# A change to a kernel

A Trainium2 kernel in Tile for eight cores. Each change is traced through the code before it is run; then its result is given, and at the end why.

## The inputs

From the reference program:

~~~python
D_MODEL = 2048
BATCH = 1
SEQ = 256
DEPTH = 1
D_CONV = 512
N_CONV_GROUPS = 4
D_ATT = 1024
N_HEADS = 8
HEAD_DIM = 128
D_CFM = 512
N_CFM_GROUPS = 4
D_MIX = D_CONV + D_ATT + D_CFM
D_IN = 3 * D_CONV + 3 * D_ATT + 2 * D_CFM
SHORT_CONV_W = 3
CFM_CONV_W = 31
MOBA_BLOCK = 256
MOBA_TOPK = 3
Q_CHUNK = 64
N_GROUPS = 4
EXPERTS_PER_GROUP = 8
N_EXPERTS = N_GROUPS * EXPERTS_PER_GROUP
TOPK_IN_GROUP = 2
D_EXPERT = 512
ROW_BLOCK = 128
EPS = 1e-6
NEG = -1e30
kernel_name = 'hymba_parallel_conv_moba_conformer_hmoe'
_drawn_inputs = setup_float32
def setup_float32(seed: int = 0) -> dict:
    key = jax.random.key(0)
    ks = jax.random.split(key, 20)
    L, D = DEPTH, D_MODEL
    def nrm(k, shape, scale):
        return jax.random.normal(k, shape, jnp.float32) * scale
    return {
        'x': nrm(ks[0], (BATCH, SEQ, D), 1.0),
        'norm1_g': 1.0 + nrm(ks[1], (L, D), 0.01),
        'w_in': nrm(ks[2], (L, D, D_IN), D ** -0.5),
        'conv_a_w': nrm(ks[3], (L, SHORT_CONV_W, D_CONV), SHORT_CONV_W ** -0.5),
        'conv_c_w': nrm(ks[4], (L, CFM_CONV_W, D_CFM), CFM_CONV_W ** -0.5),
        'conv_c_b': nrm(ks[5], (L, D_CFM), 0.01),
        'ln_c_g': 1.0 + nrm(ks[6], (L, D_CFM), 0.01),
        'ln_c_b': nrm(ks[7], (L, D_CFM), 0.01),
        'w_out': nrm(ks[8], (L, D_MIX, D), D_MIX ** -0.5),
        'norm2_g': 1.0 + nrm(ks[9], (L, D), 0.01),
        'router_g_w': nrm(ks[10], (L, D, N_GROUPS), D ** -0.5),
        'router_g_b': nrm(ks[11], (L, N_GROUPS), 0.01),
        'router_e_w': nrm(ks[12], (L, D, N_EXPERTS), D ** -0.5),
        'router_e_b': nrm(ks[13], (L, N_EXPERTS), 0.01),
        'w_gate': nrm(ks[14], (L, N_EXPERTS, D, D_EXPERT), D ** -0.5),
        'w_up': nrm(ks[15], (L, N_EXPERTS, D, D_EXPERT), D ** -0.5),
        'w_down': nrm(ks[16], (L, N_EXPERTS, D_EXPERT, D), D_EXPERT ** -0.5),
        'final_g': 1.0 + nrm(ks[17], (D,), 0.01),
    }
def setup_float32(seed=0):
    import zlib
    import numpy as np
    out = dict(_drawn_inputs(seed))
    spreads = {}
    factors = {'norm1_g': 2.909,
     'conv_c_b': 3.441,
     'ln_c_g': 14.004,
     'ln_c_b': 49.054,
     'norm2_g': 3.218,
     'router_g_b': 8.883,
     'router_e_b': 19.693,
     'final_g': 180.779}
    for name, (base, spread) in spreads.items():
        noise = np.random.default_rng([zlib.crc32(name.encode()), seed]).standard_normal(out[name].shape)
        drawn = base * np.exp(spread * noise) if base else spread * noise
        out[name] = __import__('jax').numpy.asarray(drawn.astype(out[name].dtype))
    for name, factor in factors.items():
        out[name] = (out[name] * factor).astype(out[name].dtype)
    return out
def setup_inputs():
    return {k: jnp.asarray(v).astype(jnp.bfloat16) for k, v in setup_float32(0).items()}
~~~

## The kernel

This version passes the check below. Parts that the changes do not touch are left out, as marked.

~~~python
import ml_dtypes
import numpy as np
import concourse.bass as bass
from concourse import mybir
from concourse.libnrt import PhysicalAddress, get_dma_mask_from_physical, logical_to_physical_core_id
BF = mybir.dt.bfloat16
F16 = mybir.dt.float16
F32 = mybir.dt.float32
ALU = mybir.AluOpType
ACTF = mybir.ActivationFunctionType
AX = mybir.AxisListType
AXES = ("core_a", "core_b", "hbm")
EPS = 1e-6
C = 64
C0 = 64
NE = 4
NB = 3
def input_shard_spec():
    return {
        "conv_a_w": (None, None, AXES),
        "conv_c_w": (None, None, AXES),
        "conv_c_b": (None, AXES),
        "ln_c_g": (None, AXES),
        "ln_c_b": (None, AXES),
        "w_out": (None, None, AXES),
        "router_g_w": (None, AXES, None),
        "router_e_w": (None, AXES, None),
        "w_gate": (None, AXES, None, None),
        "w_up": (None, AXES, None, None),
        "w_down": (None, AXES, None, None),
    }
def _core_of_rank(arm, rank):
    phys = logical_to_physical_core_id(arm.logical - arm.logical % 8 + rank, arm.node_id_4)
    return PhysicalAddress.from_phys(phys), get_dma_mask_from_physical(arm.pa.phys, phys)
def _consts(nc):
    p = np.arange(128)
    ident = (p[:, None] == p[None, :]).astype(np.float32)
# ... lines 38 to 47 left out
    own = np.zeros((8, 128, 2, 32), np.float32)
# ... lines 49 to 52 left out
    own = own.reshape(8 * 128, 64).astype(ml_dtypes.bfloat16)
    slope = np.zeros((8, 128, 1), np.float32)
    for r in range(8):
        slope[r] = 2.0 ** (-(r + 1))
# ... lines 57 to 60 left out
        nc.inline_tensor(own, name="ktab_own"),
        nc.inline_tensor(slope.reshape(1024, 1), name="ktab_slope"),
    )
def kernel(tc, ins, outs):
    nc = tc.nc
    out = outs[0][0]
    tab_i, tab_b, tab_f, tab_own, tab_slope = _consts(nc)
    sy, act, dve, pool_e, pe = nc.sync, nc.scalar, nc.vector, nc.gpsimd, nc.tensor
    stream = []
    def load(out_ap, in_ap, depth=5):
        i = sy.dma_start(out=out_ap, in_=in_ap)
        if len(stream) >= depth:
            tc.add_manual_dep(
                i.ins,
                stream[-depth].ins.name,
                mybir.DependencyInfo(mybir.DependencyClass.Sync, mybir.DependencyReason.DATA),
                reason="stream depth",
            )
        stream.append(i)
# ... lines 80 to 82 left out
    ):
        st_lg = cst.tile([128, 2, 37], F32, name="lg")
        xn_all = cst.tile([128, 2, 8, 256], BF, name="xn_all")
        identb = cst.tile([128, 128], BF, name="identb")
        tabb = cst.tile([128, 128 + 64 + 2 * C], BF, name="tabb")
        tabf = cst.tile([128, 256], F32, name="tabf")
        own = cst.tile([128, 2, 32], BF, name="own")
        slope = cst.tile([128, 1], F32, name="slope")
        gT2 = cst.tile([128, 16], F32, name="gT2")
        rbias = cst.tile([128, 36], BF, name="rbias")
        tri, sel, iota, iota_all = tabb[:, 0:128], tabb[:, 128:192], tabb[:, 192 : 192 + C], tabb[:, 192 + C : 192 + 2 * C]
        identf, grpf = tabf[:, 0:128], tabf[:, 128:256]
        gf = cst.tile([128, 512], BF, name="gf")
        onesb = cst.tile([128, 128], BF, name="onesb")
        onesf = cst.tile([128, 128], F32, name="onesf")
        act.dma_start(out=identb[:], in_=tab_i[:])
        x_sb = wp.tile([128, 2, 2048], BF, name="x_sb", tag="Xg0")
        xv = ins["x"][0].rearrange("(c p) d -> p c d", p=128)
        for q in range(4):
            load(x_sb[:, :, 512 * q : 512 * q + 512], xv[:, :, 512 * q : 512 * q + 512])
        pid_sp = sy.partition_id()
        pid_dve = dve.partition_id()
        pid_pool = pool_e.partition_id()
        epst = cst.tile([128, 1], F32, name="epst")
        act.preload_act_table_set("natural_log_exp_and_others")
        pool_e.memset(epst[:], EPS)
        pool_e.memset(onesb[:], 1.0)
        def rsqrt(dst, src, scale, part=slice(0, 128)):
            act.activation(dst, src, ACTF.Ln, bias=epst[part], scale=scale)
            act.activation(dst, dst, ACTF.Exp, scale=-0.5)
        pool_e.memset(onesf[:], 1.0)
        def load_expert(e, slot):
            gs = ins["w_gate"][0, e].rearrange("(p k) f -> p k f", p=128)
            us = ins["w_up"][0, e].rearrange("(p k) f -> p k f", p=128)
            ds_ = ins["w_down"][0, e].rearrange("(k p) f -> p k f", p=128)
            gt, dt_ = [], []
            for q in range(4):
                g = wp.tile([128, 4, 2, 512], BF, name="wgu", tag=f"{slot}g{q}")
                gt.append(g)
                for s in range(2):
                    k0 = 4 * q + 2 * s
                    load(g[:, 2 * s : 2 * s + 2, 0, :], gs[:, k0 : k0 + 2])
                    load(g[:, 2 * s : 2 * s + 2, 1, :], us[:, k0 : k0 + 2])
            for q in range(4):
                d = wp.tile([128, 4, 512], BF, name="wd", tag=f"{slot}d{q}")
                dt_.append(d)
                for s in range(2):
                    if e == 3 and q == 3:
                        load(d[:, :, 256 * s : 256 * s + 256], ds_[:, :, 512 * q + 256 * s : 512 * q + 256 * s + 256])
                    else:
                        load(d[:, 2 * s : 2 * s + 2], ds_[:, 2 * s : 2 * s + 2, 512 * q : 512 * q + 512])
            return gt, dt_
        with tc.sbuf_pool(name="pa", bufs=1) as pa, tc.psum_pool(name="psd", bufs=1) as pd, tc.psum_pool(name="psa", bufs=7) as psp:
            def bank():
                return psp.tile([128, 512], F32, name="bk", tag="bk")
            def bankb():
                return psp.tile([128, 1024], BF, name="bkb", tag="bk")
            ln_src = pa.tile([1, 512], F32, name="ln_src")
            ln_dst = pa.tile([8, 512], F32, name="ln_dst")
            ac_src = pa.tile([128, 2, 256], BF, name="ac_src")
            ac_dst = pa.tile([128, 8, 2, 256], BF, name="ac_dst")
            yb_src = pa.tile([128, 256], F16, name="yb_src")
            yb_dst = pa.tile([128, 8, 256], F16, name="yb_dst")
            st_src = pa.tile([128, 2, 37], F32, name="st_src")
            st_dst = pa.tile([128, 8, 2, 37], F32, name="st_dst")
            xn_src = pa.tile([128, 2, 256], BF, name="xn_src")
            cc_ctx = tc.collective(
                replica_groups=[list(range(8))],
                shared_outs=[ln_dst[:], ac_dst[:], yb_dst[:], st_dst[:], xn_all[:]],
                sems=6,
            )
            cc = cc_ctx.__enter__()
            s_ln, s_ya, s_yb, s_st, s_xn, s_yc = cc.sems
            gv = pa.tile([16, 128], BF, name="gv")
            act.dma_start(out=gv[:], in_=ins["norm1_g"][0].rearrange("(k p) -> k p", p=128))
            win = ins["w_in"][0].rearrange("(k p) c -> p k c", p=128)
            w12 = wp.tile([128, 16, 256], BF, name="w12", tag="Xg3")
            wq = wp.tile([128, 16, 128], BF, name="wq", tag="Xd0")
            wk = wp.tile([128, 16, 128], BF, name="wk", tag="Xd1")
            wv = wp.tile([128, 16, 128], BF, name="wv", tag="Xd2")
            wb = wp.tile([128, 16, 64], BF, name="wb", tag="Xd3")
            for dst, off, wid in (
                (w12[:, :, 0:64], 512, 64),
                (w12[:, :, 64:128], 4608, 64),
                (w12[:, :, 128:192], 1024, 64),
                (w12[:, :, 192:256], 5120, 64),
                (wq[:], 1536, 128),
                (wk[:], 2560, 128),
                (wv[:], 3584, 128),
                (wb[:], 0, 64),
            ):
                if off == 1536:
                    sy.dma_start(out=tabf[:], in_=tab_f[:])
                    sy.dma_start(out=slope[:], in_=tab_slope[bass.ds(pid_sp * 128, 128), :])
                if off == 3584:
                    sy.dma_start(out=tabb[:], in_=tab_b[:])
                    sy.dma_start(out=own[:], in_=tab_own[bass.ds(pid_sp * 128, 128), :].rearrange("p (c m) -> p c m", c=2))
                    for j in range(4):
                        sy.dma_start(out=gf[32 * j : 32 * j + 32], in_=ins["final_g"][512 * j : 512 * j + 512].rearrange("(o f) -> o f", o=1).to_broadcast([32, 512]))
                for h in range(2):
                    load(dst[:, 8 * h : 8 * h + 8], win[:, 8 * h : 8 * h + 8, bass.ds(pid_sp * wid + off, wid)])
            cw = pa.tile([31, 128], BF, name="cw")
# ... lines 185 to 187 left out
            cvec = pa.tile([128, 3], BF, name="cvec")
# ... lines 189 to 191 left out
            rw = pa.tile([128, 2, 36], BF, name="rw")
# ... lines 193 to 196 left out
            g2l = pa.tile([128, 18], BF, name="g2l")
# ... lines 198 to 200 left out
            )
            pool_e.dma_start(out=g2l[:, 2:18], in_=ins["norm2_g"][0].rearrange("(p k) -> p k", p=128))
            gT = pa.tile([128, 16], F32, name="gT")
            cwT = pa.tile([128, 31], F32, name="cwT")
            cvf = pa.tile([128, 5], F32, name="cvf")
            R = pa.tile([128, 256], F32, name="R")
            hi = wp.tile([128, 16, 256], BF, name="hi", tag="Xg1")
            lo = wp.tile([128, 16, 256], BF, name="lo", tag="Xg2")
            scr = wp.tile([128, 2048], BF, name="scr", tag="Bd3")
            scr2 = wp.tile([128, 2048], BF, name="scr2", tag="Bd2")
            bias = pa.tile([128, 2, 256], F32, name="bias")
            g2f = pa.tile([128, 2], F32, name="g2f")
            rwg = pa.tile([128, 2, 36], F32, name="rwg")
            xl = pa.tile([128, 2, 256], BF, name="xl")
            xl_flat = xl[:].rearrange("p a b -> p (a b)")
            wac = pa.tile([128, 8, 256], BF, name="wac")
            wyb = pa.tile([128, 8, 256], BF, name="wyb")
# ... lines 218 to 223 left out
            def fpa(name, w=256):
                return pa.tile([128, w], F32, name=name)
            ms = tc.manual_schedule(engines={mybir.EngineType.PE, mybir.EngineType.Activation, mybir.EngineType.DVE, mybir.EngineType.Pool})
            ms.__enter__()
            cbuf = wp.tile([128, 4, 256], F32, name="cbuf", tag="Bd1")
            zbuf = wp.tile([128, 1024], F32, name="zbuf", tag="Bd0")
            zp, dr = zbuf[:, 0:286], zbuf[:, 512:768]
            pT = pa.tile([128, 2, 256], F32, name="pT")
# ... lines 232 to 244 left out
            dps = pd.tile([128, 512], F32, name="dps")
            def warm(n):
                for _ in range(n):
                    pe.matmul(dps[:, 0:128], onesb[:], onesb[:], start=True, stop=True)
            def warm512(n):
                for _ in range(n):
                    pe.matmul(dps[:], onesb[:], xl_flat, start=True, stop=True)
            warm(20)
            gps = bankb()
            pe.transpose(gps[:, 0:16], gv[:], identb[0:16, 0:16])
            dve.tensor_copy(gT[:], gps[:, 0:16])
            p1 = bank()
            def xpose(k):
                xt = bankb()
                for c in range(2):
                    pe.transpose(xt[:, c * 128 : c * 128 + 128], x_sb[:, c, 128 * k : 128 * k + 128], identb[:])
                act.activation(hi[:, k], xt[:, 0:256], ACTF.Copy, scale=gT[:, k : k + 1])
                dve.scalar_tensor_tensor(lo[:, k], xt[:, 0:256], gT[:, k : k + 1], hi[:, k], ALU.mult, ALU.subtract)
            def pstep(ps, w, k, mcols=128):
                pe.matmul(ps[0:mcols, 0:256], w[:, k], hi[:, k], start=(k == 0), stop=False)
                pe.matmul(ps[0:mcols, 0:256], w[:, k], lo[:, k], start=False, stop=(k == 15))
            LAG = 12
            for k in range(16 + LAG):
                if k < 16:
                    xpose(k)
                if k >= LAG:
                    pstep(p1, w12[:, :, 0:128], k - LAG)
            ss = pa.tile([128, 2], F32, name="ss")
            rstd = pa.tile([128, 2], F32, name="rstd")
            rstdq = pa.tile([128, 2], F32, name="rstdq")
            act.activation(scr[:], x_sb[:, 0], ACTF.Square, accum_out=ss[:, 0:1])
            dve.scalar_tensor_tensor(scr2[:], x_sb[:, 1], 1.0, x_sb[:, 1], ALU.mult, ALU.mult, accum_out=ss[:, 1:2])
            rsqrt(rstd[:], ss[:], 1.0 / 2048)
            for c in range(2):
                dve.tensor_scalar(dr[:, 128 * c : 128 * c + 128], identf, rstd[:, c : c + 1], None, ALU.mult)
            dve.tensor_scalar(rstdq[:], rstd[:], 128.0**-0.5, None, ALU.mult)
            dve.tensor_copy(xl[:], x_sb[:, :, bass.ds(pid_dve * 256, 256)])
            p2 = bank()
            for k in range(12):
                pstep(p2, w12[:, :, 128:256], k)
            rps = bank()
            pe.matmul(rps[:, 0:256], onesf[:], dr, start=True, stop=True)
            act.copy(R[:], rps[:, 0:256])
            for k in range(12, 16):
                pstep(p2, w12[:, :, 128:256], k)
            cps = bankb()
            pe.transpose(cps[:, 0:31], cw[:], identb[0:31, 0:31])
            act.copy(cwT[:], cps[:, 0:31])
            t1, t2 = fpa("t1"), fpa("t2")
            dve.tensor_tensor(t1[:], p1[:, 0:256], R[:], ALU.mult)
            dve.tensor_tensor(t2[:], p2[:, 0:256], R[:], ALU.mult)
            hp = slice(64, 128)
            act.preload_act_table_set("sigmoid_and_others")
            act.activation(t2[hp], t2[hp], ACTF.Sigmoid)
            act.preload_act_table_set("natural_log_exp_and_others")
            dve.tensor_tensor(zp[:, 30:286], t1[:], t2[:], ALU.mult)
            pq = bank()
            for k in range(16):
                pstep(pq, wq, k)
            pk = bank()
            for k in range(16):
                pstep(pk, wk, k)
            qT, kT = fpa("qT"), fpa("kT")
            v = pa.tile([128, 2, 128], F32, name="v")
            sc = [bank(), bank()]
            def value(c):
                pv = bank()
                for k in range(16):
                    pe.matmul(pv[:, 0:128], hi[:, k, 128 * c : 128 * c + 128], wv[:, k], start=(k == 0), stop=False)
                    pe.matmul(pv[:, 0:128], lo[:, k, 128 * c : 128 * c + 128], wv[:, k], start=False, stop=(k == 15))
                return pv
            zz = fpa("zz", 512)
            cv = zz[:, 0:256]
            cv2, cv3 = cbuf[:, 0], cbuf[:, 1]
            sm = pa.tile([128, 2, 256], F32, name="sm")
            mx = pa.tile([128, 2, 3], F32, name="mx")
            ND = 21
            act.activation(cv3, zp[:, 0:256], ACTF.Copy, scale=cwT[:, 0:1])
            for j in range(1, 31 - ND):
                pr = cbuf[:, 2 + j % 2]
                act.activation(pr, zp[:, j : j + 256], ACTF.Copy, scale=cwT[:, j : j + 1])
                pool_e.tensor_tensor(cv3, cv3, pr, ALU.add)
                if j == 3:
                    act.copy(qT[:], pq[:, 0:256])
            dve.tensor_scalar(cv, zp[:, 30:286], cwT[:, 30:31], cvf[:, 0:1], ALU.mult, ALU.add)
            dve.tensor_scalar(cv2, zp[:, 29:285], cwT[:, 29:30], None, ALU.mult)
            for i, j in enumerate(range(28, 30 - ND, -1)):
                o = cv2 if i % 2 else cv
                dve.scalar_tensor_tensor(o, zp[:, j : j + 256], cwT[:, j : j + 1], o, ALU.mult, ALU.add)
                if i == 12:
                    dve.tensor_tensor(kT[:], pk[:, 0:256], R[:], ALU.mult)
            dve.tensor_tensor(cv, cv, cv2, ALU.add)
            dve.tensor_tensor(cv, cv, cv3, ALU.add)
            act.activation(zz[hp, 256:512], cv[hp], ACTF.Square)
            eB = load_expert(1, "B")
            pv = [value(0)]
            for c in range(2):
                wdt = 128 * (c + 1)
                pe.matmul(sc[c][:, 0:wdt], qT[:, 128 * c : 128 * c + 128], kT[:, 0:wdt], start=True, stop=True)
            pv.append(value(1))
            lps = bank()
            pe.matmul(lps[0:1, :], onesf[hp, 0:1], zz[hp, :], start=True, stop=True)
            act.copy(ln_src[:], lps[0:1, :])
            n = cc.remote_dma_broadcast_einops(ln_dst[:], ln_src[:], remote_sem=s_ln, repeat="R p f -> S (R p) f")
            cc.wait_inc(s_ln, n, acquire=[ln_dst[:]])
            for c in range(2):
                wdt = 128 * (c + 1)
                s = sm[:, c, 0:wdt]
                dve.scalar_tensor_tensor(s, sc[c][:, 0:wdt], rstdq[:, c : c + 1], bias[:, c, 0:wdt], ALU.mult, ALU.add)
                dve.tensor_reduce(mx[:, c, 0:1], s, AX.X, ALU.max, negate=True)
                act.activation(s, s, ACTF.Exp, bias=mx[:, c, 0:1], accum_out=mx[:, c, 1:2])
            for c in range(2):
                act.activation(v[:, c], pv[c][:, 0:128], ACTF.Copy, scale=rstd[:, c : c + 1])
# ... lines 358 to 362 left out
            p3 = bank()
            def bstep(k):
                pe.matmul(p3[0:64, 0:256], wb[:, k], hi[:, k], start=(k == 0), stop=(k == 15))
                pe.matmul(p3[64:128, 0:256], wb[:, k], lo[:, k], start=(k == 0), stop=(k == 15))
            for k in range(14):
                bstep(k)
            for c in range(2):
                for b in range(c + 1):
                    tp = bank()
                    pe.transpose(tp[:, 0:128], sm[:, c, 128 * b : 128 * b + 128], identf)
                    act.copy(pT[:, b, 128 * c : 128 * c + 128], tp[:, 0:128])
            for k in range(14, 16):
                bstep(k)
            xps = [bank(), bank()]
            for m in range(2):
                for c in range(2):
# ... lines 379 to 387 left out
            var, zc = lw[hp, 0:256], lw[hp, 256:512]
            mean = zz[hp, 256:512]
            act.copy(bg[lo64], p3[hp, 0:256])
            act.activation(mean, lsum[hp, 0:256], ACTF.Copy, scale=1.0 / 512)
            act.copy(yb_src[:], yps[:, 0:256])
            n = cc.remote_dma_broadcast_einops(yb_dst[:], yb_src[:], remote_sem=s_yb, repeat="R p f -> S p R f")
            cc.wait_inc(s_yb, n, acquire=[yb_dst[:]])
            dve.tensor_tensor(var, mean, mean, ALU.mult)
            dve.scalar_tensor_tensor(var, lsum[hp, 256:512], 1.0 / 512, var, ALU.mult, ALU.subtract)
# ... lines 397 to 400 left out
            dve.tensor_tensor(bg[lo64], bg[lo64], p3[lo64, 0:256], ALU.add)
# ... lines 402 to 409 left out
            n = cc.remote_dma_broadcast_einops(ac_dst[hp], ac_src[hp], remote_sem=s_yc, repeat="R p c f -> S p R c f")
            cc.wait_inc(s_yc, n, acquire=[ac_dst[hp]])
            dve.tensor_tensor(ac_src[lo64, 1], yac[lo64], ac_src[lo64, 0], ALU.subtract)
            n = cc.remote_dma_broadcast_einops(ac_dst[lo64], ac_src[lo64], remote_sem=s_ya, repeat="R p c f -> S p R c f")
            cc.wait_inc(s_ya, n, acquire=[ac_dst[lo64]])
            xnT = pa.tile([128, 2, 256], F32, name="xnT")
            for m in range(2):
# ... lines 417 to 438 left out
            n = cc.remote_dma_broadcast_einops(st_dst[:], st_src[:], remote_sem=s_st, repeat="R p c f -> S p R c f")
            cc.wait_inc(s_st, n, acquire=[st_dst[:]])
            n = cc.remote_dma_broadcast_einops(xn_all[:], xn_src[:], remote_sem=s_xn, repeat="R p c f -> S p c R f")
            cc.wait_inc(s_xn, n, acquire=[xn_all[:]])
            warm512(28)
            dve.tensor_reduce(st_lg[:], st_dst[:].rearrange("p r c f -> p c f r"), AX.X, ALU.add)
# ... lines 445 to 450 left out
        ):
            def bank():
                return psp.tile([128, 512], F32, name="bk", tag="bk")
            def bankb():
                return psp.tile([128, 1024], BF, name="bkb", tag="bk")
# ... lines 456 to 459 left out
            rstd2 = cst.tile([128, 2], F32, name="rstd2")
# ... lines 461 to 463 left out
            gm = cst.tile([128, 2, 1], F32, name="gm")
            dve.tensor_reduce(gm[:], lg[:, :, 0:4], AX.X, ALU.max)
            eg = cst.tile([128, 2, 4], F32, name="eg")
            dve.tensor_tensor(eg[:], lg[:, :, 0:4], gm[:].to_broadcast([128, 2, 4]), ALU.subtract)
            pen = cst.tile([128, 2, 4], F32, name="pen")
            dve.tensor_scalar(pen[:], eg[:], 0.0, -1e30, ALU.is_lt, ALU.mult)
            act.activation(eg[:], eg[:], ACTF.Exp)
            le = cst.tile([128, 2, 32], F32, name="le")
            mx8 = cst.tile([128, 2, 8], F32, name="mx8")
# ... lines 473 to 480 left out
            lel = cst.tile([128, 2, NE], F32, name="lel")
            dve.tensor_copy(lel[:], le[:, :, bass.ds(pid_dve * NE, NE)])
            m1 = cst.tile([128, 2, NE], F32, name="m1")
            m2 = cst.tile([128, 2, NE], F32, name="m2")
            A = cst.tile([128, 2, NE], F32, name="A")
            Ab = cst.tile([128, 2, NE], BF, name="Ab")
            G = cst.tile([128, 2, NE], F32, name="G")
# ... lines 488 to 497 left out
            pos = cst.tile([128, 2, NE], F32, name="pos")
# ... lines 499 to 501 left out
            P = pb.tile([128, 2, NE, C], BF, name="P")
            GPd = pb.tile([128, 2, NE, 2, C], BF, name="GPd")
# ... lines 504 to 506 left out
            pg = cst.tile([128, 2, 1], F32, name="pg")
            dve.tensor_reduce(pg[:], eg[:], AX.X, ALU.add)
            e2 = cst.tile([128, 2, 1], F32, name="e2")
            dve.tensor_tensor(e2[:], mx8[:, :, 1:2], mx8[:, :, 0:1], ALU.subtract)
            act.activation(e2[:], e2[:], ACTF.Exp)
            gg = cst.tile([128, 2, 2], F32, name="gg")
# ... lines 513 to 520 left out
            cmax = cst.tile([128, 1], F32, name="cmax")
            cint = cst.tile([128, 1], mybir.dt.int32, name="cint")
            pos_x = cst.tile([128, 2, NB, NE], F32, name="pos_x")
            g_x = cst.tile([128, 2, NB, NE], F32, name="g_x")
# ... lines 525 to 529 left out
            h2T = pb.tile([128, 16, NE, C], BF, name="h2T")
# ... lines 531 to 543 left out
            gpt = pb.tile([128, NE, 256], BF, name="gpt")
# ... lines 545 to 549 left out
            y_sb = pb.tile([128, NE, 4, 256], BF, name="y_sb")
            def activate(gu):
                sg = pb.tile([128, 256], F32, name="sg")
                sl = act.activation(sg[:], gu[:, 0:256], ACTF.Silu)
                hb = pb.tile([128, 256], BF, name="hb")
                dve.tensor_tensor(hb[:], sg[:], gu[:, 256:512], ALU.mult)
                ht = bankb()
                for fi in range(2):
                    pe.transpose(ht[:, 128 * fi : 128 * fi + 128], hb[:, 128 * fi : 128 * fi + 128], identb[:])
                hT = pb.tile([128, 2, 2, C], BF, name="hT")
                dve.tensor_copy(hT[:].rearrange("p a b s -> p (a b s)"), ht[:, 0:256])
                return hT, sl
            def gu_step(gu, lhs, rhs, k):
                for h in range(2):
                    pe.matmul(gu[64 * h : 64 * h + 64, :], lhs, rhs[:, :, 256 * h : 256 * h + 256], start=(k == 0), stop=(k == 15))
            def gate_up_mm(e, gu=None, ks=range(16)):
                wgt, _ = experts[e]
                gu = gu or bank()
                for k in ks:
                    gu_step(gu, h2T[:, k, e], wgt[k // 4][:, k % 4], k)
                return gu
            def down(w, hT, dst, i):
                yp = bank()
                for f in range(4):
                    h, fi = f // 2, f % 2
                    for dh in range(2):
                        pe.matmul(yp[64 * dh : 64 * dh + 64, 0:256], hT[:, fi, h], w[:, f, 256 * dh : 256 * dh + 256], start=(f == 0), stop=(f == 3))
                if i % 2:
                    act.copy(dst, yp[:, 0:256])
                else:
                    dve.tensor_copy(dst, yp[:, 0:256])
            def downs(e, hT):
                for q in range(4):
                    down(experts[e][1][q], hT, y_sb[:, e, q], q)
            fin2 = psf.tile([128, 512], F32, name="fin2")
            def warm(n):
                for _ in range(n):
                    pe.matmul(fin2[0:64, 0:256], onesb[:, 0:64], tabb[:, 0:256], start=True, stop=True, skip_group_check=True)
# ... lines 588 to 591 left out
            extra = wp.tile([128, 2, 2048], BF, name="extra", tag="Bg3")
            pool_e.memset(extra[:], 0.0)
            load_max = nc.values_load(cint[0:1, 0:1], min_val=0, max_val=256, skip_runtime_bounds_check_because="a count of 256 tokens")
            with tc.If(load_max > C0, preferred_fallthrough_block=False):
                with tc.For_i(0, NB, 1) as b, tc.For_i(0, NE, 1) as e:
                    i = b * NE + e
                    sel_x = pb.tile([128, 2, 2], F32, name="sel_x")
                    dve.tensor_copy(sel_x[:, :, 0:1], pos_x[:].rearrange("p c b e -> p c (b e)")[:, :, bass.ds(i, 1)])
                    dve.tensor_copy(sel_x[:, :, 1:2], g_x[:].rearrange("p c b e -> p c (b e)")[:, :, bass.ds(i, 1)])
                    px = pb.tile([128, 2, C], BF, name="px")
                    gx = pb.tile([128, 2, 2, C], BF, name="gx")
# ... lines 603 to 607 left out
                    gxt = pb.tile([128, 256], BF, name="gxt")
# ... lines 609 to 612 left out
                    hx = pb.tile([128, 16, C], BF, name="hx")
# ... lines 614 to 622 left out
                    for k2 in range(8):
                        wx = wp.tile([128, 2, 2, 512], BF, name="wx", tag=f"Bd{k2 % 2}")
# ... lines 625 to 629 left out
                    yx = pb.tile([128, 4, 256], BF, name="yx")
                    for q in range(4):
                        dx = wp.tile([128, 4, 512], BF, name="dx", tag=f"Bd{2 + q % 2}")
# ... lines 633 to 649 left out
            rs_dst = wp.tile([128, 4, 2, 512], BF, name="rs_dst", tag="Bg0")
            rs_src = wp.tile([128, 4, 2, 512], BF, name="rs_src", tag="Bg1")
            fall = wp.tile([128, 8, 512], BF, name="fall", tag="Bg2")
            fo = pb.tile([128, 512], BF, name="fo")
            pool_e.memset(fall[:], 0.0)
            def scatter(banks, es, q, off, w, first):
                for i, e in enumerate(es):
                    for c in range(2):
# ... lines 658 to 671 left out
            ) as cc:
                fin = psf.tile([128, 512], F32, name="fin")
# ... lines 674 to 687 left out
                f1 = pb.tile([128, 1], F32, name="f1")
                f2 = pb.tile([128, 1], F32, name="f2")
                def preacc(q):
                    acc = [bank(), bank()]
                    scatter(acc, range(3), q, 0, 256, (True, True))
                    for dh in range(2):
                        o = extra[:, :, 512 * q + 256 * dh : 512 * q + 256 * dh + 256]
                        dve.tensor_tensor(o, acc[dh][:].rearrange("p (c f) -> p c f", c=2), o, ALU.add)
# ... lines 696 to 702 left out
                fs = pb.tile([128, 512], BF, name="fs")
                fs2 = pb.tile([128, 256], BF, name="fs2")
                fg = pb.tile([128, 512], F32, name="fg")
                pieces = [(q, 0, 512) for q in range(3)] + [(3, 0, 256), (3, 256, 256)]
                def start3(i):
                    q, off, wid = pieces[i]
                    w = wid // 2
                    col = 512 * q + off
                    acc = [bank(), bank()]
                    pe.matmul(acc[0][:, 0 : 2 * w], identb[:], extra[:, :, col : col + w], start=True, stop=True, skip_group_check=True)
                    return acc
                def down3(i, acc):
                    q, off, wid = pieces[i]
                    w = wid // 2
                    wd = experts[3][1][q]
                    yp = bank()
                    for f in range(4):
                        h, fi = f // 2, f % 2
                        for dh in range(2):
                            pe.matmul(
                                yp[64 * dh : 64 * dh + 64, 0:w], hT[:, fi, h], wd[:, f, off + w * dh : off + w * dh + w], start=(f == 0), stop=(f == 3)
                            )
                    dve.tensor_copy(y_sb[:, 3, q, off // 2 : off // 2 + w], yp[:, 0:w])
                def view(t, i):
                    q, off, wid = pieces[i]
                    return t[:, q].rearrange("p c f -> p (c f)")[:, 2 * off : 2 * off + 2 * wid].rearrange("p (c f) -> p c f", c=2)
                def fold(i):
                    j, off, wid = pieces[i]
                    js = slice(32 * j, 32 * j + 32)
# ... lines 732 to 745 left out
                tc.add_manual_dep(
# ... lines 747 to 749 left out
                for i, (q, off, wid) in enumerate(pieces):
# ... lines 751 to 763 left out
                    )
                    cc.wait_inc(cc.sems[i], n, acquire=[dst])
                for i in range(4):
                    fold(i)
# ... lines 768 to 777 left out
                r3 = pb.tile([128, 1], F32, name="r3")
# ... lines 779 to 781 left out
                for arm in tc.SwitchCoreId([mybir.EngineType.Pool]):
# ... lines 783 to 785 left out
                    if rank == 0:
                        total = sum(_core_of_rank(arm, r)[1].bit_count() for r in range(8))
                        cc.wait_inc(cc.sems[5], total, acquire=[fall[:]])
                ov = out.rearrange("(c r a) (j f) -> j c a r f", c=2, r=8, j=4)
                for j in range(4):
# ... lines 791 to 795 left out
~~~

## The check

Each version is built for the chip and then run in the instruction-level simulator with its race detector on. The run must end, and the outputs must be finite and agree with the reference within bounds. A version can fail by a data race, a semaphore race, a deadlock, NaN or inf, wrong values, a read of memory that it has not written, or a refusal by the build. The simulator fills memory that was never written with NaN and refuses most reads of bytes that still belong to an earlier tile. Tile gives a tile its slot at its first write; tiles of one tag take their slots in the order in which the code first writes them, while other ready work may be reordered; a deadlock over slots is found when the kernel is built.

## Change 1, to the kernel above

~~~diff
--- before.py
+++ after.py
@@ -17,6 +17,8 @@
 NB = 3
 def input_shard_spec():
     return {
+        "norm1_g": (None, "hbm"),
+        "w_in": (None, "hbm", None),
         "conv_a_w": (None, None, AXES),
         "conv_c_w": (None, None, AXES),
         "conv_c_b": (None, AXES),
@@ -95,12 +97,18 @@
         gf = cst.tile([128, 512], BF, name="gf")
         onesb = cst.tile([128, 128], BF, name="onesb")
         onesf = cst.tile([128, 128], F32, name="onesf")
+        pid_sp = sy.partition_id()
+        par_sp = pid_sp % 2
         act.dma_start(out=identb[:], in_=tab_i[:])
-        x_sb = wp.tile([128, 2, 2048], BF, name="x_sb", tag="Xg0")
+        act.dma_start(out=tabf[:], in_=tab_f[:])
+        x_sb = wp.tile([128, 2, 1024], BF, name="x_sb", tag="Xg0")
         xv = ins["x"][0].rearrange("(c p) d -> p c d", p=128)
-        for q in range(4):
-            load(x_sb[:, :, 512 * q : 512 * q + 512], xv[:, :, 512 * q : 512 * q + 512])
-        pid_sp = sy.partition_id()
+        for q in range(2):
+            load(x_sb[:, :, 512 * q : 512 * q + 512], xv[:, :, bass.ds(par_sp * 1024 + 512 * q, 512)])
+        pid_pe = pe.partition_id()
+        par_pe = pid_pe % 2
+        pid_act = act.partition_id()
+        par_act = pid_act % 2
         pid_dve = dve.partition_id()
         pid_pool = pool_e.partition_id()
         epst = cst.tile([128, 1], F32, name="epst")
@@ -143,44 +151,54 @@
             ac_dst = pa.tile([128, 8, 2, 256], BF, name="ac_dst")
             yb_src = pa.tile([128, 256], F16, name="yb_src")
             yb_dst = pa.tile([128, 8, 256], F16, name="yb_dst")
+            pd_ = wp.tile([128, 8, 256], F32, name="pair_dst", tag="Xg2")
+            ps_ = wp.tile([128, 4, 256], F32, name="pair_src", tag="Bd3")
+            pair_dst = [pd_[:, i] for i in range(6)]
+            pair_src = [ps_[:, i] for i in range(4)] + [pd_[:, i] for i in (6, 7)]
+            ss = pa.tile([128, 2], F32, name="ss")
+            ssr = pa.tile([128, 2], F32, name="ssr")
             st_src = pa.tile([128, 2, 37], F32, name="st_src")
             st_dst = pa.tile([128, 8, 2, 37], F32, name="st_dst")
             xn_src = pa.tile([128, 2, 256], BF, name="xn_src")
             cc_ctx = tc.collective(
                 replica_groups=[list(range(8))],
-                shared_outs=[ln_dst[:], ac_dst[:], yb_dst[:], st_dst[:], xn_all[:]],
-                sems=6,
+                shared_outs=[ln_dst[:], ac_dst[:], yb_dst[:], st_dst[:], xn_all[:], ssr[:], pd_[:]],
+                sems=13,
             )
             cc = cc_ctx.__enter__()
-            s_ln, s_ya, s_yb, s_st, s_xn, s_yc = cc.sems
-            gv = pa.tile([16, 128], BF, name="gv")
+            s_ln, s_ya, s_yb, s_st, s_xn, s_yc = cc.sems[:6]
+            def pair_send(dst, src, sem):
+                for arm in tc.SwitchCoreId([mybir.EngineType.Pool], n=128):
+                    peer = PhysicalAddress.from_phys(arm.pa.phys ^ 1)
+                    mask = get_dma_mask_from_physical(arm.pa.phys, arm.pa.phys ^ 1)
+                    cc.remote_dma(dst, src, remote_sem=sem, pid=peer.pnc, routing_id=peer.rid, dma_engine_mask=mask)
+                cc.wait_inc(sem, 16, acquire=[dst])
+            gv = pa.tile([8, 128], BF, name="gv")
             act.dma_start(out=gv[:], in_=ins["norm1_g"][0].rearrange("(k p) -> k p", p=128))
             win = ins["w_in"][0].rearrange("(k p) c -> p k c", p=128)
-            w12 = wp.tile([128, 16, 256], BF, name="w12", tag="Xg3")
-            wq = wp.tile([128, 16, 128], BF, name="wq", tag="Xd0")
-            wk = wp.tile([128, 16, 128], BF, name="wk", tag="Xd1")
-            wv = wp.tile([128, 16, 128], BF, name="wv", tag="Xd2")
-            wb = wp.tile([128, 16, 64], BF, name="wb", tag="Xd3")
-            for dst, off, wid in (
-                (w12[:, :, 0:64], 512, 64),
-                (w12[:, :, 64:128], 4608, 64),
-                (w12[:, :, 128:192], 1024, 64),
-                (w12[:, :, 192:256], 5120, 64),
-                (wq[:], 1536, 128),
-                (wk[:], 2560, 128),
-                (wv[:], 3584, 128),
-                (wb[:], 0, 64),
+            w12 = wp.tile([128, 8, 512], BF, name="w12", tag="Xg3")
+            wq = wp.tile([128, 8, 256], BF, name="wq", tag="Xd0")
+            wk = wp.tile([128, 8, 256], BF, name="wk", tag="Xd1")
+            wv = wp.tile([128, 8, 256], BF, name="wv", tag="Xd2")
+            wb = wp.tile([128, 8, 128], BF, name="wb", tag="Xd3")
+            xl = pa.tile([128, 2, 256], BF, name="xl")
+            xl_flat = xl[:].rearrange("p a b -> p (a b)")
+            mine, peer = pid_sp * 64, (pid_sp // 2) * 128 + (1 - par_sp) * 64
+            for i, (col, off) in enumerate(
+                ((peer, 512), (peer, 4608), (peer, 1024), (peer, 5120), (mine, 512), (mine, 4608), (mine, 1024), (mine, 5120))
             ):
-                if off == 1536:
-                    sy.dma_start(out=tabf[:], in_=tab_f[:])
-                    sy.dma_start(out=slope[:], in_=tab_slope[bass.ds(pid_sp * 128, 128), :])
-                if off == 3584:
-                    sy.dma_start(out=tabb[:], in_=tab_b[:])
-                    sy.dma_start(out=own[:], in_=tab_own[bass.ds(pid_sp * 128, 128), :].rearrange("p (c m) -> p c m", c=2))
-                    for j in range(4):
-                        sy.dma_start(out=gf[32 * j : 32 * j + 32], in_=ins["final_g"][512 * j : 512 * j + 512].rearrange("(o f) -> o f", o=1).to_broadcast([32, 512]))
+                load(w12[:, :, 64 * i : 64 * i + 64], win[:, :, bass.ds(col + off, 64)])
+            sy.dma_start(out=slope[:], in_=tab_slope[bass.ds(pid_sp * 128, 128), :])
+            for w_, off in ((wq, 1536), (wk, 2560), (wv, 3584)):
                 for h in range(2):
-                    load(dst[:, 8 * h : 8 * h + 8], win[:, 8 * h : 8 * h + 8, bass.ds(pid_sp * wid + off, wid)])
+                    load(w_[:, 4 * h : 4 * h + 4], win[:, 4 * h : 4 * h + 4, bass.ds((pid_sp // 2) * 256 + off, 256)])
+            for i, col in enumerate((mine, peer)):
+                load(wb[:, :, 64 * i : 64 * i + 64], win[:, :, bass.ds(col, 64)])
+            load(xl[:], xv[:, :, bass.ds(pid_sp * 256, 256)])
+            sy.dma_start(out=tabb[:], in_=tab_b[:])
+            sy.dma_start(out=own[:], in_=tab_own[bass.ds(pid_sp * 128, 128), :].rearrange("p (c m) -> p c m", c=2))
+            for j in range(4):
+                sy.dma_start(out=gf[32 * j : 32 * j + 32], in_=ins["final_g"][512 * j : 512 * j + 512].rearrange("(o f) -> o f", o=1).to_broadcast([32, 512]))
             cw = pa.tile([31, 128], BF, name="cw")
             dve.memset(cw[:], 0.0)
             pool_e.dma_start(out=cw[28:31, 0:64], in_=ins["conv_a_w"][0])
@@ -200,19 +218,16 @@
                 in_=ins["norm2_g"][0, bass.ds(pid_pool * 256, 256)].rearrange("(m p) -> p m", p=128),
             )
             pool_e.dma_start(out=g2l[:, 2:18], in_=ins["norm2_g"][0].rearrange("(p k) -> p k", p=128))
-            gT = pa.tile([128, 16], F32, name="gT")
+            gT = pa.tile([128, 8], F32, name="gT")
             cwT = pa.tile([128, 31], F32, name="cwT")
             cvf = pa.tile([128, 5], F32, name="cvf")
             R = pa.tile([128, 256], F32, name="R")
-            hi = wp.tile([128, 16, 256], BF, name="hi", tag="Xg1")
-            lo = wp.tile([128, 16, 256], BF, name="lo", tag="Xg2")
-            scr = wp.tile([128, 2048], BF, name="scr", tag="Bd3")
-            scr2 = wp.tile([128, 2048], BF, name="scr2", tag="Bd2")
+            hl = wp.tile([128, 2, 8, 256], BF, name="hl", tag="Xg1")
+            hi, lo = hl[:, 0], hl[:, 1]
+            scrs = wp.tile([128, 2, 1024], BF, name="scr", tag="Bd2")
             bias = pa.tile([128, 2, 256], F32, name="bias")
             g2f = pa.tile([128, 2], F32, name="g2f")
             rwg = pa.tile([128, 2, 36], F32, name="rwg")
-            xl = pa.tile([128, 2, 256], BF, name="xl")
-            xl_flat = xl[:].rearrange("p a b -> p (a b)")
             wac = pa.tile([128, 8, 256], BF, name="wac")
             wyb = pa.tile([128, 8, 256], BF, name="wyb")
             wo = ins["w_out"][0]
@@ -249,70 +264,86 @@
             def warm512(n):
                 for _ in range(n):
                     pe.matmul(dps[:], onesb[:], xl_flat, start=True, stop=True)
-            warm(20)
+            warm(16)
             gps = bankb()
-            pe.transpose(gps[:, 0:16], gv[:], identb[0:16, 0:16])
-            dve.tensor_copy(gT[:], gps[:, 0:16])
+            pe.transpose(gps[:, 0:8], gv[:], identb[0:8, 0:8])
+            dve.tensor_copy(gT[:], gps[:, 0:8])
             p1 = bank()
+            p2 = bank()
             def xpose(k):
                 xt = bankb()
                 for c in range(2):
                     pe.transpose(xt[:, c * 128 : c * 128 + 128], x_sb[:, c, 128 * k : 128 * k + 128], identb[:])
                 act.activation(hi[:, k], xt[:, 0:256], ACTF.Copy, scale=gT[:, k : k + 1])
                 dve.scalar_tensor_tensor(lo[:, k], xt[:, 0:256], gT[:, k : k + 1], hi[:, k], ALU.mult, ALU.subtract)
-            def pstep(ps, w, k, mcols=128):
-                pe.matmul(ps[0:mcols, 0:256], w[:, k], hi[:, k], start=(k == 0), stop=False)
-                pe.matmul(ps[0:mcols, 0:256], w[:, k], lo[:, k], start=False, stop=(k == 15))
-            LAG = 12
-            for k in range(16 + LAG):
-                if k < 16:
+            def pstep(out_, lhs, k):
+                pe.matmul(out_, lhs, hi[:, k], start=(k == 0), stop=False)
+                pe.matmul(out_, lhs, lo[:, k], start=False, stop=(k == 7))
+            def proj(out_, w):
+                for k in range(8):
+                    pstep(out_, w[:, k], k)
+            def pair_add(ps, i, w=256):
+                pe.matmul(ps, identf, pair_dst[i][:, 0:w], start=False, stop=True, skip_group_check=True)
+            LAG = 5
+            for k in range(8 + LAG):
+                if k < 8:
                     xpose(k)
                 if k >= LAG:
-                    pstep(p1, w12[:, :, 0:128], k - LAG)
-            ss = pa.tile([128, 2], F32, name="ss")
+                    pstep(p1[:, 256:512], w12[:, k - LAG, 0:128], k - LAG)
+            own_, oth = slice(0, 256), slice(256, 512)
             rstd = pa.tile([128, 2], F32, name="rstd")
             rstdq = pa.tile([128, 2], F32, name="rstdq")
-            act.activation(scr[:], x_sb[:, 0], ACTF.Square, accum_out=ss[:, 0:1])
-            dve.scalar_tensor_tensor(scr2[:], x_sb[:, 1], 1.0, x_sb[:, 1], ALU.mult, ALU.mult, accum_out=ss[:, 1:2])
-            rsqrt(rstd[:], ss[:], 1.0 / 2048)
+            act.activation(scrs[:, 0], x_sb[:, 0], ACTF.Square, accum_out=ss[:, 0:1])
+            dve.scalar_tensor_tensor(scrs[:, 1], x_sb[:, 1], 1.0, x_sb[:, 1], ALU.mult, ALU.mult, accum_out=ss[:, 1:2])
+            pair_send(ssr[:], ss[:], cc.sems[6])
+            act.copy(pair_src[0], p1[:, oth])
+            pair_send(pair_dst[0], pair_src[0], cc.sems[7])
+            proj(p2[:, oth], w12[:, :, 128:256])
+            act.copy(pair_src[1], p2[:, oth])
+            pair_send(pair_dst[1], pair_src[1], cc.sems[8])
+            proj(p1[:, own_], w12[:, :, 256:384])
+            dve.tensor_tensor(rstd[:], ss[:], ssr[:], ALU.add)
+            rsqrt(rstd[:], rstd[:], 1.0 / 2048)
             for c in range(2):
                 dve.tensor_scalar(dr[:, 128 * c : 128 * c + 128], identf, rstd[:, c : c + 1], None, ALU.mult)
             dve.tensor_scalar(rstdq[:], rstd[:], 128.0**-0.5, None, ALU.mult)
-            dve.tensor_copy(xl[:], x_sb[:, :, bass.ds(pid_dve * 256, 256)])
-            p2 = bank()
-            for k in range(12):
-                pstep(p2, w12[:, :, 128:256], k)
             rps = bank()
             pe.matmul(rps[:, 0:256], onesf[:], dr, start=True, stop=True)
             act.copy(R[:], rps[:, 0:256])
-            for k in range(12, 16):
-                pstep(p2, w12[:, :, 128:256], k)
+            proj(p2[:, own_], w12[:, :, 384:512])
             cps = bankb()
             pe.transpose(cps[:, 0:31], cw[:], identb[0:31, 0:31])
             act.copy(cwT[:], cps[:, 0:31])
             t1, t2 = fpa("t1"), fpa("t2")
-            dve.tensor_tensor(t1[:], p1[:, 0:256], R[:], ALU.mult)
-            dve.tensor_tensor(t2[:], p2[:, 0:256], R[:], ALU.mult)
+            dve.tensor_tensor(t1[:], p1[:, own_], pair_dst[0], ALU.add)
+            dve.tensor_tensor(t1[:], t1[:], R[:], ALU.mult)
+            dve.tensor_tensor(t2[:], p2[:, own_], pair_dst[1], ALU.add)
+            dve.tensor_tensor(t2[:], t2[:], R[:], ALU.mult)
             hp = slice(64, 128)
             act.preload_act_table_set("sigmoid_and_others")
             act.activation(t2[hp], t2[hp], ACTF.Sigmoid)
             act.preload_act_table_set("natural_log_exp_and_others")
             dve.tensor_tensor(zp[:, 30:286], t1[:], t2[:], ALU.mult)
+            def dyn(w, other):
+                sel_ = (1 - par_pe if other else par_pe) * 128
+                return [w[:, k, bass.ds(sel_, 128)] for k in range(8)]
+            def proj_dyn(out_, w, other):
+                for k, lhs in enumerate(dyn(w, other)):
+                    pstep(out_, lhs, k)
             pq = bank()
-            for k in range(16):
-                pstep(pq, wq, k)
+            proj_dyn(pq[:, oth], wq, True)
+            proj_dyn(pq[:, own_], wq, False)
             pk = bank()
-            for k in range(16):
-                pstep(pk, wk, k)
+            proj_dyn(pk[:, oth], wk, True)
             qT, kT = fpa("qT"), fpa("kT")
             v = pa.tile([128, 2, 128], F32, name="v")
-            sc = [bank(), bank()]
             def value(c):
                 pv = bank()
-                for k in range(16):
-                    pe.matmul(pv[:, 0:128], hi[:, k, 128 * c : 128 * c + 128], wv[:, k], start=(k == 0), stop=False)
-                    pe.matmul(pv[:, 0:128], lo[:, k, 128 * c : 128 * c + 128], wv[:, k], start=False, stop=(k == 15))
+                for k in range(8):
+                    pe.matmul(pv[:, 0:256], hi[:, k, 128 * c : 128 * c + 128], wv[:, k], start=(k == 0), stop=False)
+                    pe.matmul(pv[:, 0:256], lo[:, k, 128 * c : 128 * c + 128], wv[:, k], start=False, stop=(k == 7))
                 return pv
+            pv = []
             zz = fpa("zz", 512)
             cv = zz[:, 0:256]
             cv2, cv3 = cbuf[:, 0], cbuf[:, 1]
@@ -324,24 +355,46 @@
                 pr = cbuf[:, 2 + j % 2]
                 act.activation(pr, zp[:, j : j + 256], ACTF.Copy, scale=cwT[:, j : j + 1])
                 pool_e.tensor_tensor(cv3, cv3, pr, ALU.add)
-                if j == 3:
-                    act.copy(qT[:], pq[:, 0:256])
+                if j == 1:
+                    act.copy(pair_src[2], pq[:, oth])
+                    pair_send(pair_dst[2], pair_src[2], cc.sems[9])
+                    pair_add(pq[:, own_], 2)
+                    proj_dyn(pk[:, own_], wk, False)
+                    pv.append(value(0))
+                if j == 6:
+                    act.copy(pair_src[3], pk[:, oth])
+                    pair_send(pair_dst[3], pair_src[3], cc.sems[10])
+                    pair_add(pk[:, own_], 3)
+                    pv.append(value(1))
+                    act.copy(qT[:], pq[:, own_])
             dve.tensor_scalar(cv, zp[:, 30:286], cwT[:, 30:31], cvf[:, 0:1], ALU.mult, ALU.add)
             dve.tensor_scalar(cv2, zp[:, 29:285], cwT[:, 29:30], None, ALU.mult)
             for i, j in enumerate(range(28, 30 - ND, -1)):
                 o = cv2 if i % 2 else cv
                 dve.scalar_tensor_tensor(o, zp[:, j : j + 256], cwT[:, j : j + 1], o, ALU.mult, ALU.add)
-                if i == 12:
-                    dve.tensor_tensor(kT[:], pk[:, 0:256], R[:], ALU.mult)
+                if i == 18:
+                    dve.tensor_tensor(kT[:], pk[:, own_], R[:], ALU.mult)
             dve.tensor_tensor(cv, cv, cv2, ALU.add)
             dve.tensor_tensor(cv, cv, cv3, ALU.add)
             act.activation(zz[hp, 256:512], cv[hp], ACTF.Square)
             eB = load_expert(1, "B")
-            pv = [value(0)]
+            p3 = bank()
+            for k in range(8):
+                for x_, st in ((hi, 0), (lo, 7)):
+                    for h in range(2):
+                        pe.matmul(
+                            p3[64 * h : 64 * h + 64, 0:256], wb[:, k, 64 * h : 64 * h + 64], x_[:, k], start=(k == 0 and st == 0), stop=(k == 7 and st == 7)
+                        )
+            sc = [bank(), bank()]
             for c in range(2):
                 wdt = 128 * (c + 1)
                 pe.matmul(sc[c][:, 0:wdt], qT[:, 128 * c : 128 * c + 128], kT[:, 0:wdt], start=True, stop=True)
-            pv.append(value(1))
+            vs = pair_src[4].rearrange("p (c f) -> p c f", c=2)
+            for c in range(2):
+                act.activation(vs[:, c], pv[c][:, bass.ds((1 - par_act) * 128, 128)], ACTF.Copy, scale=rstd[:, c : c + 1])
+            pair_send(pair_dst[4], pair_src[4], cc.sems[11])
+            act.copy(pair_src[5][0:64], p3[64:128, 0:256])
+            pair_send(pair_dst[5][0:64], pair_src[5][0:64], cc.sems[12])
             lps = bank()
             pe.matmul(lps[0:1, :], onesf[hp, 0:1], zz[hp, :], start=True, stop=True)
             act.copy(ln_src[:], lps[0:1, :])
@@ -353,26 +406,20 @@
                 dve.scalar_tensor_tensor(s, sc[c][:, 0:wdt], rstdq[:, c : c + 1], bias[:, c, 0:wdt], ALU.mult, ALU.add)
                 dve.tensor_reduce(mx[:, c, 0:1], s, AX.X, ALU.max, negate=True)
                 act.activation(s, s, ACTF.Exp, bias=mx[:, c, 0:1], accum_out=mx[:, c, 1:2])
-            for c in range(2):
-                act.activation(v[:, c], pv[c][:, 0:128], ACTF.Copy, scale=rstd[:, c : c + 1])
+            vr = pair_dst[4].rearrange("p (c f) -> p c f", c=2)
+            for c in range(2):
+                act.activation(v[:, c], pv[c][:, bass.ds(par_act * 128, 128)], ACTF.Copy, scale=rstd[:, c : c + 1])
+                pool_e.tensor_tensor(v[:, c], v[:, c], vr[:, c], ALU.add)
             for c in range(2):
                 wdt = 128 * (c + 1)
                 s = sm[:, c, 0:wdt]
                 dve.reciprocal(mx[:, c, 2:3], mx[:, c, 1:2])
                 dve.tensor_scalar(s, s, mx[:, c, 2:3], None, ALU.mult)
-            p3 = bank()
-            def bstep(k):
-                pe.matmul(p3[0:64, 0:256], wb[:, k], hi[:, k], start=(k == 0), stop=(k == 15))
-                pe.matmul(p3[64:128, 0:256], wb[:, k], lo[:, k], start=(k == 0), stop=(k == 15))
-            for k in range(14):
-                bstep(k)
             for c in range(2):
                 for b in range(c + 1):
                     tp = bank()
                     pe.transpose(tp[:, 0:128], sm[:, c, 128 * b : 128 * b + 128], identf)
                     act.copy(pT[:, b, 128 * c : 128 * c + 128], tp[:, 0:128])
-            for k in range(14, 16):
-                bstep(k)
             xps = [bank(), bank()]
             for m in range(2):
                 for c in range(2):
@@ -387,7 +434,6 @@
             lw = fpa("lw", 512)
             var, zc = lw[hp, 0:256], lw[hp, 256:512]
             mean = zz[hp, 256:512]
-            act.copy(bg[lo64], p3[hp, 0:256])
             act.activation(mean, lsum[hp, 0:256], ACTF.Copy, scale=1.0 / 512)
             act.copy(yb_src[:], yps[:, 0:256])
             n = cc.remote_dma_broadcast_einops(yb_dst[:], yb_src[:], remote_sem=s_yb, repeat="R p f -> S p R f")
@@ -398,7 +444,7 @@
             dve.tensor_tensor(zc, cv[hp], mean, ALU.subtract)
             rsqrt(var, var, 1.0, hp)
             dve.tensor_tensor(zc, zc, var, ALU.mult)
-            dve.tensor_tensor(bg[lo64], bg[lo64], p3[lo64, 0:256], ALU.add)
+            dve.tensor_tensor(bg[lo64], p3[lo64, 0:256], pair_dst[5][lo64], ALU.add)
             dve.tensor_tensor(bg[lo64], bg[lo64], R[lo64], ALU.mult)
             dve.tensor_tensor(yac[lo64], bg[lo64], cv[lo64], ALU.mult)
             act.preload_act_table_set("silu_and_others")
~~~

### Trace

1. Hunks in order.
 - `norm1_g` and `w_in` become sharded over "hbm" (1024 rows a core).
 - `x_sb` becomes [128,2,1024], holding the half of D chosen by `par_sp`. `tabf` moves to the act queue, and PE and ACT get partition ids.
 - New `pd_` (tag Xg2), `ps_` (tag Bd3) and `ssr`; 13 semaphores; `pair_send`.
 - Weights become 8 k-steps wide with paired columns; `xl` is loaded from DRAM.
 - `hi` and `lo` share `hl` (Xg1); `scrs` sits in Bd2.
 - p1, p2, pq and pk are split into `own_` and `oth` halves of one bank, with exchanges.
 - Value and gate (`p3`) parts are exchanged; `p3` moves earlier.
 - The late `bstep` loops and the `bg` copy go.

2. Do the row halves agree? Core r loads x columns `par_sp*1024 + 512q`, for q=0,1. AXES ends in "hbm", so that axis is taken as the rank's lowest bit, and `w_in`'s shard holds rows par*1024 onward. `norm1_g` has 1024 values, so `gv[8,128]` is exact, and `identb[0:8,0:8]` transposes it to 8 columns of `gT`. Row 128k+p meets x column 128k+p for k=0..7. These agree.

3. Column check for r=3: `mine`=192, `peer`=1*128+0=128, which is core 2's 64-column start. The first four blocks of w12 (0:256) are the peer's, in the order 512, 4608, 1024, 5120. So 0:128 gives the peer's p1 and 128:256 the peer's p2; 256:384 and 384:512 are own. For q: `(pid//2)*256`=256, own at par*128, giving 384 = 3*128. That matches the old `pid*wid`. wb holds mine, then peer.

4. Sizes. `pd_` is 8*256*4 = 8192 bytes, as is Xg2's [4,2,512] BF. `ps_` is 4096, as is Bd3. `hl` is 8192 and `scrs` 4096. No tag grows, and the new `ssr` in pa has 8 bytes.

5. Written bits in p1. The `oth` group starts at k=0 over columns 256:512 and stops at k=7; later the `own_` group's start clears the bits of the whole bank. Does that hurt `oth`? The Trainium skill's PSUM page says the clear touches bits and not data, and `oth` is complete. `act.copy(pair_src[0], p1[:, oth])` is also traced before the own group, so bank tracking orders the two. The p2 case is the same.

6. The add into pq: `pair_add` uses start=False over `own_`. pq's last start was that of the own group at k=0, which cleared the bank and then set the bits of 0:256. No start lies between, so the add accumulates. For pk: `oth` first, own started inside j==1, and pair_add at j==6 after it. `identf.T @ pair_dst` in fp32 passes the value through. pq's old evacuation had no R factor, and `qT` still has none (rstdq brings it); kT multiplies R after the sum.

7. Do the loop positions all fire? The ACT loop is `range(1, 10)`, so j==1 and j==6 occur. The DVE loop is range(28,9,-1), 19 trips with i=0..18, so `i == 18` is the last trip and kT is written. j==6 precedes it in the code, so the pk add is traced first.

8. Exchange cycles. Each Pool sequence is ss, pair 0, 1, 2, 3, 4, 5, the same on both cores. Each send depends only on local work traced before it and on earlier receptions. At j==1 the Pool add of cv3 comes before send 2, and ACT's `pr` writes at j=2,3 alternate between two cbuf rows. Program order on each engine is a consistent order, so no wait points forward. Each of sems 6..12 is used once, by one sender.

9. Is the count 16 right? `cc.wait_inc(sem, 16, ...)` stands beside existing code that sums `bit_count()` of the masks, so the increment follows engines in the mask. The send's mask is for `phys` and `phys ^ 1`, the same SEngine. Whether that mask has 16 bits is not printed. If it had fewer, the first wait would hang. A DMA's completion is 16 by the DMA page, which fits, but this place stays the least certain.

10. Are remote bytes landing in safe memory? `pd_[:]` is in `shared_outs`, named before any use, and Xg2's former tenant `lo` has moved to `hl`. Rows 0..5 are remote targets; rows 6 and 7 are local sources, disjoint from them. Each target is acquired before its reader: rows 0,1 by t1,t2; 2,3 by pair_add; 4 by v; 5[0:64] by bg, which reads only `lo64`.

11. Could load_expert(1,"B") block? `Bd3` is claimed after `ps_`'s last use, send 3 at j==6; sends 4 and 5 read `pd_` rows 6 and 7 instead. Bd2 ends at the squares, and Bd0 and Bd1 are finished before the expert load in the code. Around that wait the Sync queue holds only loads, so its wait for Bd3 delays no exchange.

12. PSUM slots, 7 of bk. During xpose: p1, p2 and rotating xt. At pk: p1 and p2 are finished by t1,t2, and rps and cps are evacuated. Then pq, pk, pv0, pv1, p3 make 5, and sc0 and sc1 make 7 at most; these need qT and kT, which empty pq and pk. lps then has room: pv0, pv1, p3, sc0, sc1, lps are 6. When tp comes, sc is consumed and pv is read by v; p3 remains until bg. The xps pair fits; the tiles in the left-out lines follow after pv is freed.

13. Operands. `t1` takes one PSUM and one SBUF input, and the Pool add on `v` is all SBUF fp32. ACT's dynamic slice of `pv` is fp32 in PSUM, at offset 0 or 128, and PE's dynamic weights are bf16 at offset 0 or 128. `pair_src[5][0:64]` from p3[64:128] moves across partitions as the removed bg copy did: one start partition each for input and output.

14. Gate: for k=0, hi starts both column halves in different quadrants; lo at k=7 stops. hi and lo now add in the same rows, so the removed two-part add is replaced by own + peer. bg = (p3 own + received)*R, as before.

15. Values: the peer scales its part by rstd before sending, and rstd comes from ss+ssr, equal on both cores up to order of addition. v is the sum of two scaled parts. ssr is acquired before the add. `v` is written by ACT and then by Pool, traced in order.

16. `xl` now comes straight from x at pid*256, the columns the old copy took. `tabf`, `slope`, `tabb`, `own` and `gf` are still all loaded in the code ahead of the sections that use them. Lines left out may touch `x_sb`, which cannot be seen.

17. Weighing: indices, bits, slots and order all close. The riskiest new access is the remote write into `pd_`, closed by its place in `shared_outs` and by `acquire=[dst]`; what remains open is the fixed 16. The forecast is that it passes, with a hang the leading alternative.

Verdict before the run: it passes the check (chance of passing: 75 in 100).

### Result

The version passed the check.

## Why change 1 passed

A near version read memory that it had not written, or went out of bounds:

~~~text
concourse.bass_interp.WorkerFailure: Worker process crashed during simulation: 1 (exit code 1), 2 (exit code 1), 3 (exit code 1), 4 (exit code 1), 5 (exit code 1), 6 (exit code 1), 7 (exit code 1), 8 (exit code 1)
Worker 1 raised RuntimeError: Attempt to read data for sbuf tensor pair_dst_147 (id: 26) accessed memory that's uninitialized
(The other workers' errors are in this exception's `raised`, and on stderr.)
~~~

From that version to this one:

~~~diff
--- before.py
+++ after.py
@@ -336,6 +336,4 @@
             pk = bank()
             proj_dyn(pk[:, oth], wk, True)
-            pair_add(pq[:, own_], 2)
-            proj_dyn(pk[:, own_], wk, False)
             qT, kT = fpa("qT"), fpa("kT")
             v = pa.tile([128, 2, 128], F32, name="v")
@@ -346,7 +344,5 @@
                     pe.matmul(pv[:, 0:256], lo[:, k, 128 * c : 128 * c + 128], wv[:, k], start=False, stop=(k == 7))
                 return pv
-            pv = [value(0)]
-            pair_add(pk[:, own_], 3)
-            pv.append(value(1))
+            pv = []
             zz = fpa("zz", 512)
             cv = zz[:, 0:256]
@@ -363,7 +359,12 @@
                     act.copy(pair_src[2], pq[:, oth])
                     pair_send(pair_dst[2], pair_src[2], cc.sems[9])
+                    pair_add(pq[:, own_], 2)
+                    proj_dyn(pk[:, own_], wk, False)
+                    pv.append(value(0))
                 if j == 6:
                     act.copy(pair_src[3], pk[:, oth])
                     pair_send(pair_dst[3], pair_src[3], cc.sems[10])
+                    pair_add(pk[:, own_], 3)
+                    pv.append(value(1))
                     act.copy(qT[:], pq[:, own_])
             dve.tensor_scalar(cv, zp[:, 30:286], cwT[:, 30:31], cvf[:, 0:1], ALU.mult, ALU.add)
~~~

The place where the near version broke was the exchange of the q and k halves. `cc.wait_inc(sem, 16, acquire=[dst])` executes nothing and holds no engine; by the tools' settled rule it makes this core's later reads and writes of `dst` wait for the count. A read traced before that call has no such wait.

In this version `pair_add(pq[:, own_], 2)` stands directly after `pair_send(pair_dst[2], pair_src[2], cc.sems[9])`, and `pair_add(pk[:, own_], 3)` after `pair_send(pair_dst[3], pair_src[3], cc.sems[10])`. So the PE matmul that reads row 2 or row 3 waits for the peer's bytes.

The near version called both adds above the conv loop, while the sends stayed inside it at `j == 1` and `j == 6`. PE then read `pair_dst` rows that nothing had written. The message says so: `pair_dst_147` "accessed memory that's uninitialized". It names no row; row 2, read first, is likely.

The other readers keep the same order: `t1`, `t2`, `rstd`, the Pool add into `v` and the `bg` add all follow their `pair_send`.

On a chip. No chip run of this version is shown, and a pass in the simulator leaves that open.

The trace in hindsight. The forecast was right. Step 10 decided it: "Each target is acquired before its reader", with rows 2 and 3 read by pair_add; step 6 places the pk add in the loop.

Step 12 is false in "During xpose: p1, p2 and rotating xt": p2 is first written by `proj(p2[:, oth], w12[:, :, 128:256])` after that loop, so it holds no slot during it. The step's "7 at most" is a bound that is not reached: sc's first write needs qT and kT, which empty pq and pk, as the step itself says, so pv0, pv1, p3, sc0, sc1 make 5.

Step 9 guessed at the mask's size. The pass settles that 16 is met in the simulator, and that the slots suffice. Step 2's reading of "hbm" as the lowest rank bit was also a guess, borne out by the correct values.

To carry over. When a local value is replaced by one received from a peer, check that every reader of the receive buffer is traced after the `wait_inc` that acquires it, since that call orders only later accesses.
